# A change to a kernel

A Trainium2 kernel in raw Bass. Each change is traced through the code before it is run; then its result is given, and at the end why.

## The inputs

From the reference program:

~~~python
D_MODEL = 1024
BATCH = 1
SEQ = 256
DEPTH = 1
MEM_LEN = 256
MLA_NOPE = 128
MLA_ROPE = 64
MLA_V = 128
MLA_HEADS = D_MODEL // MLA_V
MLA_KV_RANK = 256
GLA_HEADS = 4
GLA_DK = D_MODEL // 2 // GLA_HEADS
GLA_DV = D_MODEL // GLA_HEADS
GLA_GATE_RANK = 16
GLA_GATE_NORMALIZER = 16.0
GLA_CHUNK = 64
MEM_HEADS = 4
MEM_DQK = 64
MEM_DV = D_MODEL // MEM_HEADS
N_BRANCHES = 3
D_FF = 4 * D_MODEL
ATTN_BLOCK = 128
ROPE_THETA = 10000.0
EPS = 1e-6
IN_SPLITS = (
    MLA_HEADS * (MLA_NOPE + MLA_ROPE),
    MLA_KV_RANK,
    MLA_ROPE,
    GLA_HEADS * GLA_DK,
    GLA_HEADS * GLA_DK,
    GLA_HEADS * GLA_DV,
    GLA_GATE_RANK,
    GLA_HEADS * GLA_DV,
    MEM_HEADS * MEM_DQK,
    N_BRANCHES * D_MODEL,
)
D_IN = sum(IN_SPLITS)
GRID_W = 64
CTX_LEN = 256
HEAD_DIM = 64
A_HEADS = 8
A_KV_HEADS = 2
A_GROUPS = A_HEADS // A_KV_HEADS
B_HEADS = 8
B_KV_HEADS = 2
B_GROUPS = B_HEADS // B_KV_HEADS
WINDOW = 128
BLOCK = 128
D_FF_2 = 2816
CONV_WIDTH = 3
LN_EPS = 1e-5
N_MOD = 6
def setup_inputs(seed=0):
    out = dict(first_inputs(seed))
    for name, value in second_inputs(seed + 1).items():
        if name != "x":
            out[name + "_2"] = value
    return out
def setup_inputs(seed=0):
    import zlib
    import numpy as np
    out = dict(_drawn_inputs(seed))
    spreads = {}
    factors = {'g_mix': 4.041,
     'b_gate': 8.0,
     'g_ckv': 8.0,
     'g_q_nope': 8.0,
     'g_k_nope': 8.0,
     'g_q_rope': 8.0,
     'g_k_rope': 8.0,
     'b_gla_gate': 8.0,
     'g_gla_out': 8.0,
     'g_mem': 8.0,
     'g_q_mem': 8.0,
     'g_k_mem': 8.0,
     'g_ffn': 3.334,
     'ctx_2': 8.0,
     'c_ctx_2': 6.141,
     'b_mod_2': 5.738,
     'b_in_2': 8.0,
     'attn_sink_2': 8.0,
     'q_norm_g_2': 8.0,
     'k_norm_g_2': 8.0,
     'w_branch_b_2': 2.958,
     'ln1_b_2': 2.876,
     'conv_b_2': 8.0,
     'ln2_b_2': 2.85}
    for name, (base, spread) in spreads.items():
        noise = np.random.default_rng([zlib.crc32(name.encode()), seed]).standard_normal(out[name].shape)
        drawn = base * np.exp(spread * noise) if base else spread * noise
        out[name] = jnp.asarray(drawn.astype(out[name].dtype))
    for name, factor in factors.items():
        out[name] = (out[name] * factor).astype(out[name].dtype)
    return out
~~~

## The kernel

This version passes the check below. Parts that the changes do not touch are left out, as marked.

~~~python
from contextlib import ExitStack
import numpy as np
import concourse.bass as bass
import concourse.mybir as mybir
F32 = mybir.dt.float32
F32R = mybir.dt.float32r
I32 = mybir.dt.int32
I8 = mybir.dt.int8
ALU = mybir.AluOpType
ACT = mybir.ActivationFunctionType
AX = mybir.AxisListType
P = 128
D = 1024
SEQ = 256
T = SEQ // P
KT = D // P
NEG = -1e30
EPS = 1e-6
H_MLA, NOPE, ROPE, V_MLA, KV_RANK = 8, 128, 64, 128, 256
H_GLA, DK_GLA, DV_GLA, GATE_RANK = 4, 128, 256, 16
H_MEM, DQ_MEM, DV_MEM = 4, 64, 256
# ... lines 22 to 27 left out
HEADS, KVH, HD = 8, 2, 64
# ... lines 29 to 41 left out
    def done(self, ins):
        self.n += 1
        ins.then_inc(self.sem, 1)
        self.eng.wait_ge(self.sem, self.n if self.i is None else self.n + self.per * self.i)
# ... lines 46 to 66 left out
NARROW = dict(MK0=H_MEM * DQ_MEM, AQ=GATE_RANK + H_MEM * DQ_MEM, CK=KV_RANK + ROPE)
class Plan:
    def __init__(self):
        self.no, self.unit, self.landed, self.cols = {}, {}, [], []
# ... lines 71 to 78 left out
    def bank(self, name):
        return self.no[name] % 2, self.no[name] // 2
PLAN = Plan()
# ... lines 82 to 127 left out
def pairs_t(name, n, extra={}):
    out = []
    for p in range(n):
        out += [f"{name}.PT{2 * p}", f"{name}.PT{2 * p + 1}", f"{name}.O{p}"] + extra.get(p, [])
    return out
T_USE = uses(t_names())
S_USE = uses([f"MEM.{i}" for i in range(H_MEM)] + ["gla.0.0", "gla.0.1", "gla.off"]
             + [f"gla.{s}.{t}" for s in range(1, 8) for t in range(T)]
             + [f"MLA.{i}" for i in range(H_MLA)] + [f"AB.{i}" for i in range(2 * HEADS * T)])
# ... lines 137 to 142 stand in the diff
    def __init__(self, at):
        assert at % self.LINE == 0, at
        self.at = at
# ... lines 146 to 152 left out
def hybrid_kernel(nc, a, out):
    ctx = ExitStack()
    with ctx:
        def sem(name):
            return ctx.enter_context(nc.semaphore(name))
# ... lines 158 to 164 left out
        tb = [ctx.enter_context(nc.psum_tensor(f"turned{i}", [P, COLS], F32)) for i in range(2)]
# ... lines 166 to 170 left out
        lta = [sb(f"lta_{n}", [P, KT, SEQ], F32R) for n in ("hi", "lo")]
# ... lines 172 to 199 left out
        def col(name, k=0, n=1):
            return vcol[:, ROWS[name][0] + k:ROWS[name][0] + k + n]
# ... lines 202 to 211 left out
        def ar(at, *shape):
            v = arena[:, at:at + int(np.prod(shape))]
            if len(shape) == 1:
                return v
            names = "abcd"[:len(shape)]
            return v.rearrange(f"p ({' '.join(names)}) -> p {' '.join(names)}", **dict(zip(names, shape)))
# ... lines 218 to 232 left out
        zb, ze = ar(11264, H_GLA, SEQ), ar(12288, H_GLA, SEQ)
        zflag = ar(13312, H_GLA * T, P)
        wg, aT = ar(14336, 512), ar(14848, SEQ)
        ck = ar(15360, T, 320)
        aq = ar(16000, T, 272)
        gv = ar(16544, T, D)
        gq, gk = ar(18592, T, 512), ar(19616, T, 512)
        gqd, gkd = ar(18592, H_GLA, SEQ), ar(19616, H_GLA, SEQ)
        qnT, knT = ar(15360, H_MLA, SEQ), ar(17408, H_MLA, SEQ)
        qrT, kpT = ar(19456, H_MLA // 2, SEQ), ar(20480, SEQ)
        kpe = work[:, 0, 512:768].rearrange("p (t c) -> p t c", t=T)
        room = ar(4096, T * H_MLA, NOPE)
        qh = ar(8192, T * H_MLA, NOPE + ROPE)
        kh = ar(11264, T * H_MLA, NOPE + V_MLA)[:, :, 0:NOPE]
        og_heads = ar(6144, T * H_GLA, DV_GLA)
        og_sq = probT[:].rearrange("p a b -> p (a b)").rearrange("p (h c) -> p h c", c=DV_GLA)
        memT, ctxT = ar(0, KT, SEQ), ar(8192, KT, SEQ)
        ltb = [sb(f"ltb_{n}", [P, KT, SEQ], F32R, shared) for n in ("hi", "lo")]
        last = shared.here()
        kvx = sb("kvx", [P, T, COLS], F32, shared)
        two = shared.stationary()
        msum = [work[:].rearrange("p t (j c) -> p (t j) c", c=COLS), turn]
        ff = [sb(f"ff_{n}", [P, D_FF // P, SEQ], F32R, two) for n in ("hi", "lo")]
# ... lines 256 to 260 left out
        qT = [sb(f"qT_{b}", [P, HEADS // 2, SEQ], F32, three) for b in "ab"]
        kT = [sb(f"kT_{b}", [P, KVH, 2 * SEQ], F32, three) for b in "ab"]
# ... lines 263 to 266 left out
        ym = work
# ... lines 268 to 277 left out
        t_full = [sem(f"turned_full{i}") for i in range(2)]
        t_free = [sem(f"turned_free{i}") for i in range(2)]
        s_full = [sem(f"scores_full{i}") for i in range(2)]
        s_free = [sem(f"scores_free{i}") for i in range(2)]
        lt_hi, lt_ready = sem("stationary_hi"), sem("stationary_ready")
        soft_ready = sem("maxima_ready")
        mod_landed = [sem(f"mod_landed{i}") for i in range(KT // UNIT)]
# ... lines 285 to 294 left out
        def ev(name):
            if name not in once:
                once[name] = sem(name)
            return once[name]
# ... lines 299 to 314 left out
        def keys(eng, done, br):
# ... lines 316 to 322 left out
            eng.sem_inc(ev(("kA_normed", "kB_normed")[br]), 1)
# ... lines 324 to 330 left out
                     heads(qT[1][:, t, 0:128], KVH)),
                    (heads(kvx[:, t, 256:384], KVH), stat[:, 3, 4 + 2 * t:6 + 2 * t], "k_norm_g_2",
                     heads(qT[1][:, 2 + t, 0:128], KVH)))
# ... lines 334 to 339 stand in the diff
        def rows(w, k):
            return w[k * UNIT * P:(k + 1) * UNIT * P, :].rearrange("(k p) n -> p k n", p=P)
        def loads_of(name, k):
# ... lines 343 to 363 left out
        def units_of(name):
            names = list(PLAN.unit)
            i = names.index(name)
            return (PLAN.unit[names[i + 1]] if i + 1 < len(names) else PLAN.units) - PLAN.unit[name]
        @block.sync
        def _(sp):
# ... lines 370 to 381 left out
            def panel(name):
                for k in range(units_of(name)):
                    u = PLAN.unit[name] + k
                    if k == units_of(name) - 1 and name in n_gate:
                        bias_load(name)
                    sp.wait_ge(split_ready, u + 1)
                    if name == "MK1":
                        sp.dma_start(memT[:, 2 * k:2 * k + 2, :], a["mem_t"][:, 2 * k:2 * k + 2, :])\
                          .then_inc(ev(f"memT{k}_landed"), 16)
                    if name == "DN1" and k == RING:
                        sp.wait_ge(ev("x3_residual"), 1)
                        for i, v in enumerate(("ln2_g_2", "ln2_b_2")):
                            sp.dma_start(lnrow[:, i], a[v].partition_broadcast(P)).then_inc(ev("ln2_landed"), 16)
                    if name.startswith("DN"):
                        for kk in range(UNIT):
                            r = (UNIT * k + kk) * P
                            sp.dma_start(raw[:, u % RING, kk], a["w_down_2"][r:r + P, COLS * int(name[2]):][:, 0:COLS])\
                              .then_inc(landed[u % RING], 16)
                        continue
                    for first, src in loads_of(name, k):
                        sp.dma_start(raw[:, u % RING, :, first:first + src.shape[2]], src)\
                          .then_inc(landed[u % RING], 16)
                    if name == "MK1" and k == units_of(name) - 1:
                        for t in range(T):
                            sp.dma_start(memx[:, t], a["mem"][t * P:(t + 1) * P, :]).then_inc(ev(f"mem{t}_landed"), 16)
                    if name == "MK2" and k < T:
                        sp.dma_start(x[:, k], a["x"][k * P:(k + 1) * P, :]).then_inc(ev(f"x{k}_landed"), 16)
            for name in PLAN.no:
# ... lines 410 to 436 left out
                if name == "G00":
                    b, k = T_USE["qr.1"]
                    sp.wait_ge(t_full[b], k + 1)
                    sp.dma_start(ctxT, a["ctx_t"]).then_inc(ev("ctx_landed"), 16)
                if name == "OUT1":
                    b, k = T_USE["ym.3"]
                    sp.wait_ge(t_full[b], k + 1)
# ... lines 444 to 452 left out
        def _(pool):
            order = Order(pool, pool_order)
# ... lines 455 to 478 left out
            pool.sem_inc(ev("grid_ready"), 1)
            for n, s in enumerate((64, 32, 16, 8, 4, 2, 1)):
# ... lines 481 to 486 left out
                if n < 6:
                    order.done(ins)
# ... lines 489 to 491 left out
            def mod_loads(first, n):
                with pool.Fori(first, first + n) as c:
                    for k in range(KT // UNIT):
                        pool.wait_ge(mod_free, 4 * c + k + 1)
                        pool.dma_start(wm[:, k], rows(a["w_mod_2"], k)[:, :, bass.ds(COLS * c, COLS)])\
                            .then_inc(mod_landed[k], 16)
            s, k = PLAN.bank("GQ")
            pool.wait_ge(panel_out[s], k + 2)
            mod_loads(0, 5)
            pool.wait_ge(ev("ck_normed"), 1)
            pool.wait_ge(ev("gains_landed"), 16 * len(GAIN))
            pool.wait_ge(ev("rot_ready"), 1)
            pool.wait_ge(gla_exp, 1)
            for t in range(T):
                k_rope = ck[:, t, 256:320]
                order.done(pool.tensor_tensor(k_rope, k_rope, stat[:, 3, 2 + t:3 + t].broadcast_to([P, ROPE]), ALU.mult))
                order.done(pool.tensor_tensor(k_rope, k_rope, GAIN["g_k_rope"], ALU.mult))
            rope(pool, order.done, kpe[:, :, 0:32], kpe[:, :, 32:64], ck[:, :, 256:288], ck[:, :, 288:320],
                 rot[:, 1, :, 0:32], rot[:, 0, :, 0:32], work[:, :, 768:800])
            order.done(pool.tensor_copy(kpe[:, :, 64:128], kpe[:, :, 0:64]))
            pool.sem_inc(ev("kpe_ready"), 1)
# ... lines 513 to 523 left out
            pool.sem_inc(ev("rope_turned"), 1)
# ... lines 525 to 528 left out
            for t in range(T):
                for v, _, _, square in normed(t):
                    order.done(pool.tensor_tensor(square, v, v, ALU.mult))
                pool.sem_inc(ev("ab_sq"), 1)
# ... lines 533 to 539 left out
            pool.wait_ge(t_full[b], k + 1)
# ... lines 541 to 543 left out
            pool.sem_inc(ev("qB_normed"), 1)
            pool.sem_inc(conv_free, 2)
            def conv_product(c, i=None):
# ... lines 547 to 553 left out
                pool.tensor_tensor(lo, cv[:, 2:4], hi.bitcast(F32), ALU.subtract).then_inc(conv_mul, 1)
                pool.wait_ge(conv_mul, c + 1 + 2 * d)
                pool.sem_inc(conv_free, 1)
# ... lines 557 to 563 left out
        def _(pe):
            pe.sem_inc(unit_used, RING)
            def unit(name, k, lhs, n=COLS, first_kt=None, i=None, per=0, tokens=range(T), announce=False):
                u, (s, cnt) = PLAN.unit[name] + k, PLAN.bank(name)
                du, dc = (per * i, per // 8 * i) if i is not None else (0, 0)
                kt0 = UNIT * k if first_kt is None else first_kt
                last = k == units_of(name) - 1
                if k == 0 and 0 in tokens:
                    pe.wait_ge(panel_out[s], cnt + 1 + dc)
                if 0 in tokens:
                    pe.wait_ge(split_ready, RING + u + 1 + du)
                for t in tokens:
                    for kk in range(UNIT):
                        tok = slice(t * P, (t + 1) * P)
                        pairs = [(1, whi), (0, whi), (0, wlo)]
                        for j, (part, w) in enumerate(pairs):
                            ins = pe.matmul(acc[s][:, t, 0:n], lhs[part][:, kt0 + kk, tok], w[:, u % RING, kk, 0:n],
                                            start=(k == 0 and kk == 0 and j == 0),
                                            stop=(last and kk == UNIT - 1 and j == 2))
                if T - 1 in tokens:
                    ins.then_inc(unit_used, 1)
                elif announce:
                    ins.then_inc(ev(f"{name}_first_tokens"), 1)
# ... lines 587 to 591 left out
            def panel(name, lhs, n=COLS, new=None):
                for k in range(units_of(name)):
                    if new:
                        lt_wait(new, k)
                    unit(name, k, lhs, n)
            def t_begin(name):
                b, k = T_USE[name]
                pe.wait_ge(t_free[b], k + 1)
                return tb[b], t_full[b]
# ... lines 601 to 615 left out
            def attend(name, n, scores, blocks, values, fill_a=None, fill_b=None, after=None):
# ... lines 617 to 620 left out
                for i in range(n + 1):
# ... lines 622 to 635 left out
                    if i >= 1:
                        b, k = T_USE[f"{name}.PT{i - 1}"]
                        pe.wait_ge(t_free[b], k + 2)
# ... lines 639 to 642 left out
            def attend_pairs(name, n, scores, blocks, values, fill_units, after=None, fill_rest=None):
# ... lines 644 to 651 left out
                for p in range(n):
# ... lines 653 to 663 left out
                    for e in range(2):
                        b, k = T_USE[f"{name}.PT{2 * p + e}"]
                        pe.wait_ge(t_free[b], k + 2)
# ... lines 667 to 672 left out
            def mod_panel(c):
# ... lines 674 to 677 left out
                for k in range(KT // UNIT):
# ... lines 679 to 684 left out
                    ins.then_inc(mod_free if kt < KT - 1 else full, 1)
            def mod_turn(c):
                b, k = T_USE[f"mod.{c}"]
                pe.wait_ge(t_free[b], k + 2)
# ... lines 689 to 693 left out
            def lt_wait(name, g=3):
                pe.wait_ge(lt_ready, lt_done(name, g))
            panel("MK1", ltb, new="me")
            pe.wait_ge(ev("ident_ready"), 1)
            for k in range(4):
                if k == 3:
                    pe.wait_ge(ev("h_scaled"), T)
                    turn_tokens("h", work, groups=(0, 1))
                unit("MK2", k, ltb)
            turn_tokens("h", work, groups=(2, 3))
            panel("AQ", lta, NARROW["AQ"], new="h")
            panel("GQ", lta)
            s, k = PLAN.bank("AQ")
            pe.wait_ge(panel_out[s], k + 2)
            bank, full = t_begin("aT")
            for t in range(T):
                ins = pe.transpose(bank[:, P * t:P * t + P], aq[:, t, 0:P], ident[:])
            ins.then_inc(full, 1)
            panel("CK", lta, NARROW["CK"])
            b, k = T_USE["aT"]
            pe.wait_ge(t_free[b], k + 2)
            pe.wait_ge(ev("wg_landed"), 16)
            for g in range(2):
                bank, full = t_begin(f"z.{g}")
                for j in range(2):
                    h = 2 * g + j
                    ins = pe.matmul(bank[:, 256 * j:256 * j + 256], wg[0:GATE_RANK, P * h:P * h + P],
                                    aT[0:GATE_RANK, :], start=True, stop=True)
                ins.then_inc(full, 1)
            panel("GK", lta)
            panel("MK0", ltb, 256)
            panel("V0", lta)
            for name, src in (("mqT", aq[:, :, GATE_RANK:272]), ("mkT", kvm[:, :, 0:256])):
                pe.wait_ge(ev(f"{name}_normed"), 1)
                turn_tokens(name, src, 2)
            pe.wait_ge(ev("ck_normed"), 1)
            turn_tokens("ck", ck, 2)
            for name in ("mqT", "mkT"):
                b, k = T_USE[name]
                pe.wait_ge(t_free[b], k + 2)
# ... lines 734 to 753 left out
            for g in ("gqT.0", "gqT.1", "gkT.0", "gkT.1"):
                b, k = T_USE[g]
                pe.wait_ge(t_free[b], k + 2)
# ... lines 757 to 828 left out
            for g in ("kn.2", "kn.3"):
                b, k = T_USE[g]
                pe.wait_ge(t_free[b], k + 2)
# ... lines 832 to 869 left out
            def up_turn(c, i=None):
                pe.wait_ge(up_done, c + 1 + (2 * i if i is not None else 0))
                for g in range(2):
                    b, k = T_USE[f"WU{c}.{g}"]
                    pe.wait_ge(t_free[b], k + 1 + (2 * i if i is not None else 0))
# ... lines 875 to 1024 left out
            for k in range(4):
                lt_wait("ym", k)
# ... lines 1027 to 1052 left out
            def conv_turn(c, i=None):
                s, k = PLAN.bank(f"UP{c}")
                pe.wait_ge(panel_out[s], k + 2 + (i if i is not None else 0))
                for g in range(2):
                    b, k = T_USE[f"UP{c}.{g}"]
                    pe.wait_ge(t_free[b], k + 1 + (2 * i if i is not None else 0))
# ... lines 1059 to 1062 left out
                    ins.then_inc(t_full[b], 1)
# ... lines 1064 to 1080 left out
        def _(act):
            order = Order(act, act_order)
            def split(u, i=None, per=0, landings=0):
# ... lines 1084 to 1088 left out
                act.copy(whi[:, s, :, 0:n], raw[:, s, :, 0:n]).then_inc(hi_ready, 1)
            cursor = [0]
            def ahead(pos):
                while cursor[0] < min(pos + AHEAD, PLAN.units):
                    split(cursor[0])
                    cursor[0] += 1
            def panel_wait(name, du=0):
                act.wait_ge(unit_used, RING + last_unit(name) + 1 + du)
            def evac(name, dst, n=COLS, func=ACT.Copy):
                ahead(last_unit(name) + 1)
                panel_wait(name)
                s, _ = PLAN.bank(name)
                act.activation(dst, acc[s][:, :, 0:n], func).then_inc(panel_out[s], 1)
            def lt_act(name, lt, groups=range(4), before=None):
# ... lines 1103 to 1108 stand in the diff
                        b, k = T_USE[f"{name}.{g}"]
                        act.wait_ge(t_free[b], k + 2)
                    act.copy(lt[0][:, 2 * g:2 * g + 2, :].rearrange("p a b -> p (a b)"), turn[:, g % 2])\
                        .then_inc(lt_hi, 1)
# ... lines 1113 to 1115 left out
            def t_out(name, dst, n=COLS, scale=1.0, parts=None):
                b, k = T_USE[name]
                act.wait_ge(t_full[b], k + 1)
                act.activation(dst, tb[b][0:(parts or P), 0:n], ACT.Copy, scale=scale).then_inc(t_free[b], 1)
            def attend(name, n, exps, at_scores, at_turn, blocks, after=None):
                def exp(i):
                    ahead(at_scores(i))
                    g = STEPS[name][0] + i
                    b, _ = S_USE[f"{name}.{i}"]
# ... lines 1125 to 1127 left out
                for i in range(n):
                    ahead(at_turn(i))
                    if i >= 2:
                        b, k = T_USE[f"{name}.O{i - 2}"]
                        act.wait_ge(t_full[b], k + 1)
# ... lines 1133 to 1137 left out
            def attend_pairs(name, n, exps, first, units, blocks, between=None, after=None):
                def exp(p):
                    for e in range(2):
                        i = 2 * p + e
                        g = STEPS[name][0] + i
                        b, _ = S_USE[f"{name}.{i}"]
# ... lines 1144 to 1147 left out
                for p in range(n):
                    ahead(first + units(p))
                    if p >= 1:
                        b, k = T_USE[f"{name}.O{p - 1}"]
                        act.wait_ge(t_full[b], k + 1)
                    for e in range(2):
                        t_out(f"{name}.PT{2 * p + e}", probT[:, e, 0:P * blocks], P * blocks)
                    if between:
                        between(p)
                    if p + 1 < n:
                        exp(p + 1)
                    else:
                        ahead(first + units(n))
                    if after:
                        after(p)
            act.dma_start(vcol[:], a["columns"][:, 0:96]).then_inc(ev("columns_landed"), 16)
            for g in range(4):
                lt_act("me", ltb, (g,))
                ahead(g - 2)
            for name, src, s in (("me", memx, 0), ("h", x[:], 1)):
                for t in range(T):
                    act.wait_ge(ev(f"mem{t}_landed" if name == "me" else f"x{t}_landed"), 16)
# ... lines 1170 to 1173 left out
            for name, s in (("me", 0), ("h", 1)):
                sqrt(name, stat[:, s, 2:4])
            def normed_memory(name, dst, n):
# ... lines 1177 to 1179 left out
                s, _ = PLAN.bank(name)
                for t in range(T):
                    ins = act.activation(dst[:, t], acc[s][:, t, 0:n], ACT.Copy, scale=stat[:, 0, 2 + t:3 + t])
# ... lines 1183 to 1185 left out
            lt_act("h", lta, (0, 1))
            ahead(PLAN.unit["MK2"] + 3)
            lt_act("h", lta, (2, 3))
            normed_memory("MK2", kvm[:, :, 768:1280], COLS)
            evac("AQ", aq[:], NARROW["AQ"])
            act.dma_start(wg[0:GATE_RANK, :], a["w_gla_gate"]).then_inc(ev("wg_landed"), 16)
            ahead(PLAN.unit["GQ"] + 1)
            act.wait_ge(ev("rot_arg"), 1)
            act.activation(rot[:, 0:2], rot[:, 0:2], ACT.Sin).then_inc(ev("rot_ready"), 1)
            evac("GQ", gq)
            t_out("aT", aT[0:GATE_RANK, :], 256, parts=GATE_RANK)
            evac("CK", ck, NARROW["CK"])
            act.wait_ge(ev("zb_ready"), 1)
            order.done(act.activation(ze, zb, ACT.Abs))
            ahead(PLAN.unit["GK"] + 1)
            order.done(act.activation(ze, ze, ACT.Exp, scale=-1.0))
            ahead(PLAN.unit["GK"] + 2)
            act.activation(ze, ze, ACT.Ln, bias=1.0).then_inc(ev("zln_ready"), 1)
            sqrt("ck", stat[:, 3, 0:4])
            evac("GK", gk)
            normed_memory("MK0", kvm[:, :, 0:256], 256)
            sqrt("mm", stat[:, 2, 0:16])
            evac("V0", gv[:, :, 0:COLS])
# ... lines 1209 to 1211 left out
            act.copy(ckT[0][:].rearrange("p a b -> p (a b)"), turn[:, 0]).then_inc(ev("ckT_hi"), 1)
# ... lines 1213 to 1218 left out
            def mem_after(i):
                if i == 0:
                    evac("V1", gv[:, :, COLS:2 * COLS])
                elif i < 3:
# ... lines 1223 to 1229 left out
                    if i == 1:
                        act.wait_ge(ev("columns_landed"), 16)
# ... lines 1232 to 1241 left out
            act.wait_ge(t_full[b], k + 1)
# ... lines 1243 to 1247 left out
            for s in range(1, 9):
# ... lines 1249 to 1251 left out
                act.activation(e, e, ACT.Exp).then_inc(ev("gla_expd"), 1)
# ... lines 1253 to 1281 left out
            act.wait_ge(t_free[b], k + 2)
# ... lines 1283 to 1328 left out
            def up_hi_of(c, i=None):
                d = 2 * i if i is not None else 0
                for g in range(2):
                    b, k = T_USE[f"WU{c}.{g}"]
                    act.wait_ge(t_full[b], k + 1 + d)
                    ft = 4 * c + 2 * g
                    dst = ff[0][:, ft:ft + 2, :] if i is None else ff[0][:, bass.ds(8 * i + ft, 2), :]
                    act.copy(dst.rearrange("p a b -> p (a b)"), tb[b][:]).then_inc(up_hi, 1)
            def up_relu(c, i=None):
                s, _ = PLAN.bank(f"WU{c}")
# ... lines 1339 to 1380 left out
            def ab_exps(i, slot, row, bank):
# ... lines 1382 to 1385 left out
                return act.activation(prob[:, slot, :], bank[:], ACT.Exp, bias=soft[:, row, 2:3],
                                      scale=HD ** -0.5, accum_out=soft[:, row, 4:5])
# ... lines 1388 to 1404 left out
            def oab_hi(g):
                b, k = T_USE[f"AB.O{AB_SPAN * (g + 1) - 1}"]
                act.wait_ge(t_free[b], k + 2)
                act.copy(ltb[0][:, 2 * g:2 * g + 2, :], oabT[:, 2 * g:2 * g + 2, :]).then_inc(lt_hi, 1)
# ... lines 1409 to 1423 left out
            def x3_turned(t, g):
                n = 2 * t + g
                b, k = T_USE[f"x3.{n}"]
                if n < 3:
                    act.wait_ge(t_full[b], k + 1)
                    if n >= 2:
                        act.wait_ge(lt_ready, lt_done("x3", n - 2))
# ... lines 1431 to 1434 left out
                    ins.then_inc(t_free[b], 1)
                act.wait_ge(t_free[b], k + 2)
                act.copy(ltb[0][:, 4 * g:4 * g + 4, P * t:P * t + P], turn[:, n % 2].rearrange("p (j s) -> p j s", j=4))\
                    .then_inc(lt_hi, 1)
# ... lines 1439 to 1451 left out
            def conv_of(c, i=None):
# ... lines 1453 to 1455 left out
                for j in range(4):
                    b, k = T_USE[f"UP{c}.{j // 2}"]
                    act.wait_ge(t_full[b], k + 1 + 2 * d)
                    act.activation(cv[:, j], tb[b][:, 256 * (j % 2):256 * (j % 2) + 256], ACT.Identity,
                                   bias=tap[:, 3, j:j + 1], scale=tap[:, 1, j:j + 1]).then_inc(conv_lin, 1)
                b, k = T_USE[f"UP{c}.0"]
                act.wait_ge(t_free[b], k + 2 + 2 * d)
                act.activation(sig[:], cv[:, 0:2], ACT.Sigmoid).then_inc(conv_sig, 1)
            def conv_hi(c, i=None):
# ... lines 1465 to 1467 left out
                act.copy(dst, conv[c % 2][:, 2:4]).then_inc(ev("conv_hi"), 1)
            def upv_out(c, i=None):
                s, _ = PLAN.bank(f"UP{c}")
                panel_wait(f"UP{c}", 8 * i if i is not None else 0)
                act.copy(upv[c % 2][:], acc[s][:]).then_inc(panel_out[s], 1)
# ... lines 1473 to 1489 left out
        def _(dve):
            order = Order(dve, dve_order)
            done = order.done
            for s in panel_out + t_free + s_free:
                dve.sem_inc(s, 1)
            dve.sem_inc(split_ready, RING)
            dve.sem_inc(mod_free, KT // UNIT)
            dve.sem_inc(bias_used, 2)
# ... lines 1498 to 1504 left out
            def ahead(pos):
                while cursor[0] < min(pos + AHEAD, PLAN.units):
                    split(cursor[0])
                    cursor[0] += 1
# ... lines 1509 to 1519 left out
            def biased(name, dst):
                p, n = panel_wait(name), n_gate[name]
                twice = (n // 2 + 1) + (1 if n % 2 == 0 and n >= n_gate["CX"] else 0)
                dve.wait_ge(bias_landed[n % 2], 16 * twice)
                frees(name, dve.tensor_tensor(dst, p[:], bias[:, n % 2].unsqueeze(1).broadcast_to([P, T, COLS]),
# ... lines 1525 to 1530 stand in the diff
                                      lt[0][:, 2 * g:2 * g + 2, :].bitcast(F32).rearrange("p a b -> p (a b)"),
                                      ALU.subtract).then_inc(lt_ready, 1)
                for g in groups:
                    b, k = T_USE.get(f"{name}.{g}", (0, 0))
                    src = tb[b] if sent is None else sent[:, 2 * g:2 * g + 2, :].rearrange("p a b -> p (a b)")
                    if lt_done(name, g) > 2:
                        dve.wait_ge(lt_ready, lt_done(name, g) - 2)
                    if name not in LT_SENT:
                        dve.wait_ge(t_full[b], k + 1)
                    elif name == "me":
                        dve.wait_ge(ev(f"memT{g}_landed"), 16)
# ... lines 1542 to 1552 left out
                    ins.then_inc(t_free[b] if sent is None else ev(f"{name}_scaled"), 1)
# ... lines 1554 to 1562 left out
            def squares(src, scratch, dst):
                done(dve.tensor_tensor(scratch, src, src, ALU.mult))
                done(dve.tensor_reduce(dst, scratch, AX.X, ALU.add))
# ... lines 1566 to 1570 left out
            def mod_row(c):
                b, k = T_USE[f"mod.{c}"]
                dve.wait_ge(t_full[b], k + 1)
                dve.tensor_copy(modrow[:], tb[b][0:STRIP_ROWS, :]).then_inc(t_free[b], 1)
                dve.sem_inc(mod_free, 1)
            def mod_sum_tile(total, kt, c):
# ... lines 1577 to 1583 left out
                if kt % UNIT == UNIT - 1:
                    dve.sem_inc(mod_free, 1)
                if kt == KT - 1:
                    dve.sem_inc(mod_sum, 1)
            def mod_sums(c, pos):
                n = c - MOD_CTX
                if n >= MOD_LOOP + 2:
                    b, k = T_USE[f"mod.{c - 2}"]
                    dve.wait_ge(t_full[b], k + 1)
# ... lines 1593 to 1596 left out
            def mod_out(c):
                b, k = T_USE[f"mod.{c}" if c >= MOD_CTX else f"modt.{c}"]
                dve.wait_ge(t_full[b], k + 1)
# ... lines 1600 to 1602 left out
                dve.tensor_tensor(modc[:, 4 * c:4 * c + 4], m[:, :, 0], col("b_mod_2", 4 * c, 4), ALU.add)\
                    .then_inc(t_free[b], 1)
                dve.wait_ge(t_free[b], k + 2)
            def attend(name, n, maxima, sums, weigh, at_scores, at_turn, after=None):
# ... lines 1607 to 1613 left out
                for i in range(n + 1):
# ... lines 1615 to 1621 left out
                    if i >= 1:
                        b, k = T_USE[f"{name}.O{i - 1}"]
                        dve.wait_ge(t_full[b], k + 1)
                        weigh(i - 1, soft[:, (STEPS[name][0] + i - 1) % 4, 8:10], tb[b]).then_inc(t_free[b], 1)
                    if after:
                        after(i)
            def attend_pairs(name, n, maxima, sums, weigh, first, units, after=None, early_sums=False,
# ... lines 1629 to 1644 left out
                for p in range(n):
# ... lines 1646 to 1655 left out
                    dve.wait_ge(t_full[b], k + 1)
                    weigh(p, rows_of(p), tb[b]).then_inc(t_free[b], 1)
                    if after:
                        after(p)
            dve.wait_ge(ev("columns_landed"), 16)
# ... lines 1661 to 1666 left out
            for name, s in (("me", 0), ("h", 1)):
                inverse(name, stat[:, s, 2:4])
                if name == "me":
                    dve.sem_inc(ev("me_inverse"), 1)
# ... lines 1671 to 1680 left out
            ahead(PLAN.unit["GQ"])
            evacuated("AQ")
            views = []
            for t in range(T):
                views.append((aq[:, t, GATE_RANK:272].rearrange("p (h c) -> p h c", c=DQ_MEM), stat[:, 2, 4 * t:4 * t + 4],
                              "g_q_mem"))
            for t in range(T):
                views.append((kvm[:, t, 0:256].rearrange("p (h c) -> p h c", c=DQ_MEM),
                              stat[:, 2, 8 + 4 * t:12 + 4 * t], "g_k_mem"))
            b, k = T_USE["h.3"]
            dve.wait_ge(t_full[b], k + 1)
            scratch = work[:, 0, 0:256].rearrange("p (h c) -> p h c", c=DQ_MEM)
            for v, s, _ in views[:T]:
                squares(v, scratch, s)
            ahead(PLAN.unit["GQ"] + 1)
            dve.wait_ge(ev("grid_ready"), 1)
            done(dve.tensor_reduce(strips[:], ident[:].rearrange("p (g c) -> p c g", g=STRIPS)[:, 0:2, :], AX.X, ALU.add))
            dve.wait_ge(ev("pos_landed"), 16)
            done(dve.tensor_copy(stat[:, 7, 6:8], stat[:, 7, 4:6].bitcast(I32)))
            done(dve.tensor_copy(stat[:, 7, 8:9], stat[:, 7, 2:3].bitcast(I32)))
            freq = ar(13568, 64)
            for t in range(T):
                for first, n, p in ((0, 32, stat[:, 7, 6 + t:7 + t]), (32, 16, stat[:, 7, t:t + 1]),
                                    (48, 16, stat[:, 7, 8:9])):
                    done(dve.tensor_scalar(angle[:, t, first:first + n], freq[:, first:first + n], p, None, ALU.mult))
            magic = 1.5 * 2.0 ** 23
            done(dve.tensor_scalar(turns, angle, float(1 / (2 * np.pi)), magic, ALU.mult, ALU.add))
            done(dve.tensor_scalar(turns, turns, magic, None, ALU.subtract))
            rest = 2 * np.pi
            for bits in (5, 14, 23, 60):
                part = float(np.float32(np.floor(rest * 2.0 ** bits) / 2.0 ** bits)) if bits < 60 else \
                    float(np.float32(rest))
                rest -= part
                done(dve.scalar_tensor_tensor(angle, turns, -part, angle, ALU.mult, ALU.add))
            pi = float(np.nextafter(np.float32(np.pi), np.float32(0)))
            done(dve.tensor_scalar(rot[:, 0], angle, pi, -pi, ALU.min, ALU.max))
            done(dve.scalar_tensor_tensor(turns, rot[:, 0], -1.0, rot[:, 0], ALU.mult, ALU.max))
            dve.tensor_scalar(rot[:, 1], turns, -1.0, float(np.pi / 2), ALU.mult, ALU.add)\
                .then_inc(ev("rot_arg"), 1)
            ahead(PLAN.unit["CK"])
            done(dve.memset(zflag, 1.0))
            done(dve.memset(zflag[:, :, 0:1], 0.0))
            ahead(PLAN.unit["GK"])
            for g in range(2):
                b, k = T_USE[f"z.{g}"]
                dve.wait_ge(t_full[b], k + 1)
                for j in range(2):
                    ins = dve.tensor_scalar(zb[:, 2 * g + j, :], tb[b][:, 256 * j:256 * j + 256],
                                            col("b_gla_gate", 2 * g + j), None, ALU.add)
                ins.then_inc(t_free[b], 1)
                dve.wait_ge(t_free[b], k + 2)
            dve.sem_inc(ev("zb_ready"), 1)
            evacuated("CK")
            for t in range(T):
                squares(ck[:, t:t + 1, 0:256], work[:, t:t + 1, 0:256], stat[:, 3, t:t + 1])
                squares(ck[:, t:t + 1, 256:320], work[:, t:t + 1, 0:64], stat[:, 3, 2 + t:3 + t])
            done(var(stat[:, 3, 0:2], KV_RANK))
            var(stat[:, 3, 2:4], ROPE).then_inc(ev("ck_var"), 1)
            ahead(PLAN.unit["GK"] + 2)
            dve.wait_ge(ev("zln_ready"), 1)
            done(dve.scalar_tensor_tensor(zb, zb, 0.0, ze, ALU.min, ALU.subtract))
            done(dve.tensor_scalar(zb, zb, 1.0 / 16.0, None, ALU.mult))
# ... lines 1743 to 1746 left out
            inverse("ck", stat[:, 3, 0:4])
            for t in range(T):
                done(dve.tensor_scalar(ck[:, t, 0:256], ck[:, t, 0:256], stat[:, 3, t:t + 1], None, ALU.mult))
            dve.sem_inc(ev("ck_normed"), 1)
# ... lines 1751 to 1758 left out
            for i, (v, s, gain) in enumerate(views):
                done(dve.tensor_tensor(v, v, spread(s, DQ_MEM), ALU.mult))
                done(dve.tensor_tensor(v, v, GAIN[gain].unsqueeze(1).broadcast_to([P, H_MEM, DQ_MEM]), ALU.mult))
                if i % 2 == 1:
                    ahead(PLAN.unit["V0"] + 2 + i // 2)
                    dve.sem_inc(ev(("mqT_normed", "mkT_normed")[i // 2]), 1)
            ahead(PLAN.unit["V1"])
            b, k = T_USE["ck"]
            dve.wait_ge(t_full[b], k + 1)
# ... lines 1768 to 1770 left out
            ins.then_inc(t_free[b], 1)
            dve.wait_ge(t_free[b], k + 2)
            dve.sem_inc(ev("ck_turned"), 1)
# ... lines 1774 to 1789 left out
            def mem_after(i):
                if 1 <= i < 3:
# ... lines 1792 to 1799 left out
                    if i == 1:
                        dve.wait_ge(ev("c_sig"), 1)
                        done(dve.tensor_tensor(sic[:], sic[:], vcol[:, ROWS["c_2"][0]:ROWS["c_2"][0] + 16], ALU.mult))
                        dve.sem_inc(ev("sic_ready"), 1)
            def gate_in_psum(name):
# ... lines 1805 to 1809 left out
                dve.sem_inc(bias_used, 1)
# ... lines 1811 to 1868 left out
            for g in ("gqT.0", "gqT.1", "gkT.0", "gkT.1"):
                b, k = T_USE[g]
                dve.wait_ge(t_free[b], k + 2)
# ... lines 1872 to 1974 left out
            def up_lo(c, i=None):
                for g in range(2):
                    b, _ = T_USE[f"WU{c}.{g}"]
# ... lines 1978 to 2182 left out
            def conv_taps(c, i=None):
                d, cv = i if i is not None else 0, conv[c % 2]
                for pair in range(2):
                    b, _ = T_USE[f"UP{c}.{pair}"]
# ... lines 2187 to 2254 left out
def build(nc, shapes):
    views = {}
    for name, (shape, dt) in shapes.items():
        v = nc.dram_tensor(f"in_{name}", shape, dt, kind="ExternalInput").ap()
        views[name] = v[0] if len(shape) > 1 and shape[0] == 1 else v
# ... lines 2260 to 2269 left out
~~~

## The check

Each version is built for the chip and then run in the instruction-level simulator with its race detector on. The run must end, and the outputs must be finite and agree with the reference within bounds. A version can fail by a data race, a semaphore race, a deadlock, NaN or inf, wrong values, a read of memory that it has not written, or a refusal by the build. The simulator fills memory that was never written with NaN and refuses most reads of bytes that still belong to an earlier tile.

## Change 1, to the kernel above

~~~diff
--- before.py
+++ after.py
@@ -137,6 +137,7 @@
 COLUMNS = (("g_mem", 8), ("g_mix", 8), ("g_ffn", 8), ("g_ckv", 2), ("c_2", 8), ("c_ctx_2", 8),
            ("g_q_nope", 1), ("g_k_nope", 1), ("b_gla_gate", 4), ("b_mod_2", 48))
 LT_SENT = ("me", "hc")
+LT_DIRECT = ("me", "h", "y", "h2", "ym")
 LT_ORDER = ["me", "h", "y", "hc", "h2", "x2", "oab", "ym", "x3"]
 class Room:
     LINE, END, TILE, FIRST = 64, 229344, 512, 128
@@ -334,6 +335,12 @@
         BIASED = ["G20", "G21", "G10", "G11", "G00", "G01", "CX"] + [f"IN{c}" for c in range(7)]
         STEPS = {"MEM": (0, H_MEM), "MLA": (H_MEM, H_MLA), "AB": (H_MEM + H_MLA, 2 * HEADS * T)}
         n_gate = {n: i for i, n in enumerate(BIASED)}
+        lt_gain = {"me": ("g_mem", 0, 8), "h": ("g_mix", 0, 8), "h2": ("g_ffn", 0, 8)}
+        def lt_source(name, g):
+            b, k = T_USE.get(f"{name}.{g}", (0, 0))
+            if name == "me":
+                return memT[:, 2 * g:2 * g + 2, :].rearrange("p a b -> p (a b)")
+            return tb[b][:]
         def lt_done(name, g=3):
             return 4 * LT_ORDER.index(name) + g + 1
         block = ctx.enter_context(nc.Block())
@@ -1103,6 +1110,22 @@
                 for g in groups:
                     if before:
                         before(g)
+                    if name in LT_DIRECT:
+                        if name == "me":
+                            act.wait_ge(ev(f"memT{g}_landed"), 16)
+                        else:
+                            b, k = T_USE[f"{name}.{g}"]
+                            act.wait_ge(t_full[b], k + 1)
+                        if name not in lt_gain:
+                            act.copy(lt[0][:, 2 * g:2 * g + 2, :].rearrange("p a b -> p (a b)"), lt_source(name, g))\
+                                .then_inc(lt_hi, 1)
+                            continue
+                        for kk in range(2):
+                            c = 2 * g + kk
+                            ins = act.activation(lt[0][:, c, :], lt_source(name, g)[:, 256 * kk:256 * kk + 256], ACT.Copy,
+                                                 scale=col(*lt_gain[name])[:, c:c + 1])
+                        ins.then_inc(lt_hi, 1)
+                        continue
                     if name in LT_SENT:
                         act.wait_ge(ev(f"{name}_scaled"), g + 1)
                     else:
@@ -1525,6 +1548,29 @@
                                               ALU.add))
                 dve.sem_inc(bias_used, 1)
             def lt_dve(name, lt, scale=None, shift=None, groups=range(4), between=None, sent=None):
+                def low_direct(g):
+                    b, k = T_USE.get(f"{name}.{g}", (0, 0))
+                    dve.wait_ge(lt_hi, lt_done(name, g))
+                    if name not in lt_gain:
+                        ins = dve.tensor_tensor(lt[1][:, 2 * g:2 * g + 2, :].rearrange("p a b -> p (a b)"), lt_source(name, g),
+                                                lt[0][:, 2 * g:2 * g + 2, :].bitcast(F32).rearrange("p a b -> p (a b)"),
+                                                ALU.subtract)
+                    else:
+                        for kk in range(2):
+                            c = 2 * g + kk
+                            ins = dve.scalar_tensor_tensor(lt[1][:, c, :], lt_source(name, g)[:, 256 * kk:256 * kk + 256],
+                                                           scale[:, c:c + 1], lt[0][:, c, :].bitcast(F32),
+                                                           ALU.mult, ALU.subtract)
+                    ins.then_inc(lt_ready, 1)
+                if name in LT_DIRECT:
+                    for g in groups:
+                        low_direct(g)
+                        if between:
+                            between(g)
+                        if f"{name}.{g}" in T_USE:
+                            dve.wait_ge(lt_ready, lt_done(name, g))
+                            dve.sem_inc(t_free[T_USE[f"{name}.{g}"][0]], 1)
+                    return
                 def low(g):
                     dve.wait_ge(lt_hi, lt_done(name, g))
                     dve.tensor_tensor(lt[1][:, 2 * g:2 * g + 2, :].rearrange("p a b -> p (a b)"), turn[:, g % 2],
~~~

### Trace

1. The diff, hunk by hunk.
 - `LT_DIRECT` is added: five stationary names; `LT_ORDER` is unchanged.
 - `lt_gain` and `lt_source` are added: they read `vcol` through `col`, and `memT` or PSUM `tb[b]`.
 - `lt_act`: for direct names ScalarE writes `lt[0]` straight from `memT` or `tb[b]`. It waits on `memT{g}_landed` or `t_full[b]` and increments `lt_hi`. The gain names pass a `[P, 1]` scale from `vcol`.
 - `lt_dve`: `low_direct` writes `lt[1]` from the source and `lt[0]`, waits on `lt_hi`, increments `lt_ready`, and then increments `t_free` by a plain `sem_inc`. The pass through `turn` is bypassed for these names.

2. Shapes and legality. For `me`, g = 0, `lt_source` is `[128, 512]`. kk = 0 takes columns 0 to 255 into `lt[0][:, 0, :]`, and kk = 1 takes 256 to 511 into `lt[0][:, 1, :]`. For g = 3, c is 6 and 7, inside the 8 columns of `col("g_mem", 0, 8)`. A Copy with a `[P, 1]` scale is legal: `normed_memory` uses `scale=stat[:, 0, 2 + t:3 + t]` in the same call. The VectorE form has one tensor from PSUM or SBUF and one from SBUF, so at most one PSUM tensor input, as the Trainium skill's PSUM page requires. All operands start at partition 0. This closes.

3. Semaphore counts. `lt_done("me", 0)` is 1 and `lt_done("me", 3)` is 4; `lt_done("h", 0)` is 5. Each direct group gives one `lt_hi` (on the second activation for gain names) and one `lt_ready`. ScalarE is a strict FIFO by the PSUM page, so the increment on kk = 1 follows kk = 0. The counts agree with `lt_done`, and PE's `lt_wait` still sees four steps per name.

4. Can a PSUM bank be released too soon? For `h.0`, ScalarE waits `t_full[b] >= k + 1` and reads `tb[b]`. VectorE waits `lt_hi >= 5`, so its read follows ScalarE's read. Then `dve.wait_ge(lt_ready, lt_done(name, g))` waits for VectorE's own read to complete before `dve.sem_inc(t_free[...], 1)`. PE refills only after `pe.wait_ge(t_free[b], k + 1)` in `t_begin`. The two readers of one bank never overlap within a group, and the next use of that bank needs the release. No bank conflict arises here.

5. Does VectorE still read `memT` after it lands? The old wait on `memT{g}_landed` in `lt_dve` is skipped by the `return`. ScalarE waits `act.wait_ge(ev(f"memT{g}_landed"), 16)` before its reads, and VectorE waits for the resulting `lt_hi`. The order is transitive, so `memT` is covered.

6. Which waits left with the old ScalarE path? For `me` it was `act.wait_ge(ev(f"{name}_scaled"), g + 1)`. That increment came from VectorE, whose program has `dve.wait_ge(ev("columns_landed"), 16)` standing before its stationary work. So the removed wait also ordered ScalarE after the arrival of `vcol`, but before the change ScalarE had no need to read `vcol` there.

7. Who writes `vcol` before the first new read? The ScalarE program has these neighbouring lines, with nothing left out between them:
 `act.dma_start(vcol[:], a["columns"][:, 0:96]).then_inc(ev("columns_landed"), 16)`
 `for g in range(4):` then `lt_act("me", ltb, (g,))`.
 In the first trip g = 0, `before` is None, so the first instructions after the issue are `act.wait_ge(ev("memT0_landed"), 16)` and two activations with `scale=col("g_mem", 0, 8)[:, 0:1]` and `[:, 1:2]`. These read `vcol` bytes that the DMA writes.

8. Does issue on the same ScalarE queue order the DMA before the activation? The Trainium skill's DMA page says that the ordering a kernel has is the completion semaphore: only the full 16 means that the data has landed. The DMA moves its data asynchronously on the shared engines after the sequencer issues it. The FIFO of ScalarE concerns its engine instructions, not the transfer's writes. Issue order gives nothing.

9. Does `memT0_landed` carry the missing order? It comes from SP's `sp.dma_start(memT[:, 2 * k:2 * k + 2, :], ...)` for panel MK1, preceded by `sp.wait_ge(split_ready, u + 1)`. VectorE opens with `dve.sem_inc(split_ready, RING)`, before its own `columns_landed` wait, so for the first ring of units SP can issue without any dependence on `vcol`. Two DMAs from different queues are not ordered, even though they share the engines. SP's lines 370 to 381 are left out; no printed line makes SP wait for `columns_landed`.

10. Middle and last trips. At g = 1, `ahead(-1)` has issued nothing and the read is columns 2 and 3 of the gain, after `memT1_landed`. At g = 3 it is columns 6 and 7. No trip has a wait on `columns_landed` on ScalarE. The printed one, `act.wait_ge(ev("columns_landed"), 16)`, stands in `mem_after` at i = 1, far later. VectorE waits for the columns before its own `scale[:, c:c + 1]` read, but it sits behind ScalarE in this exchange: `low_direct` waits for `lt_hi`, so VectorE cannot order ScalarE's first read.

11. The later gain names: `h` and `h2` read `g_mix` and `g_ffn` from `vcol`. By then VectorE's progress, which follows `columns_landed`, feeds waits such as those behind `sqrt`; the lines of that helper are left out, so this is not decided here. It would come after the fault of step 7 anyway.

12. `turn` reuse by remaining names: `hc` is still in `LT_SENT` and not direct, and its guard `dve.wait_ge(lt_ready, lt_done(name, g) - 2)` is counted in the same sequence, so the direct names' increments keep it meaningful. The first `hc` group waits for a count reached by `y`, which no longer touches `turn`. Nothing is lost there.

13. Could a deadlock come first? ScalarE's `me` groups need `memT` landings, which need the initial `split_ready` credit; VectorE follows from `lt_hi`, and PE from `lt_ready`. The chain has no cycle in the printed lines.

14. Weighing. The new scale operand on ScalarE reads `vcol` with no wait for the DMA that fills it. That holds on every schedule, since no semaphore links the two. The small columns transfer is issued at the start and may well land in time; the missing order is reported in either case. The forecast is a data race on `vcol` between the columns DMA and the first `me` activation, with a read of unwritten memory as the less likely form.

Verdict before the run: it fails with a data race (chance of passing: 5 in 100).

### Result

The version failed with a data race.

~~~text
RaceCondition: Single-core race (core 0)
READ(vcol_58) without proper synchronization with prior op WRITE(vcol_58) that updates columns_landed to 16, but this READ only waited on columns_landed >= 0. The prior op is SDMA packets on HWDGE queue of Activation (qActDynamicHW) engines 0,1,2,3,4,5,6,7,8,9,10,11,12,13,14,15 (#0 on engine 0).
Prior Instruction I-5508 : ACT DMACopy out=[dt.float32@vcol_58_set:[[96, 128], [1, 96]]] in=[dt.float32@in_columns_set:[[288, 128], [1, 96]]] queue=qActDynamicHW mode=Copy oob_is_err=True cce_op=AluOpType.bypass single_packet=False ant_dge_precooked=True  update:S[columns_landed]+=16
Current Instruction I-5510 : ACT Activation wait:S[memT0_landed]>=16 out=[dt.float32r@ltb_hi_81_set:[[2048, 128], [1, 256]]] in=[dt.float32@arena_77_set:[[20736, 128], [1, 256]], 0, dt.float32@vcol_58_set:[[96, 128], [1, 1]], 0] func=ActivationFunctionType.Copy 
~~~

## Trying a fix

Step 7 found this. I-5508 is the `vcol` load that raises `columns_landed` to 16; I-5510 is the activation at g = 0, kk = 0, which waits only for `memT0_landed` >= 16. One wait after the load's issue covers `me`, `h` and `h2` alike.

~~~diff
--- before.py
+++ after.py
@@ -1185,4 +1185,5 @@
                         after(p)
             act.dma_start(vcol[:], a["columns"][:, 0:96]).then_inc(ev("columns_landed"), 16)
+            act.wait_ge(ev("columns_landed"), 16)
             for g in range(4):
                 lt_act("me", ltb, (g,))
~~~

The wait for the full 16 stands before every gain read on ScalarE, and the load it waits for depends on nothing, so no cycle appears. No count or space total changes, and the later wait in `mem_after` stays harmless. The remaining risk is a second fault in left-out callers, such as a scale given for `y` or `ym` or an unexpected user of `turn`; a pass is the likelier outcome. Chance of passing: 80 in 100.

The patched version read memory that it had not written, or went out of bounds.

~~~text
RuntimeError: Attempt to read data for sbuf tensor arena_77 (id: 34) accessed memory that's potentially conflicting with
  - ltb_hi_81 (line 161, 
~~~

### A second try, on top of the first

The race on `vcol` is gone, so the first cause held; a second fault that it hid now shows. The message, cut after `line 161,`, refuses a read of `arena_77` in bytes that `ltb_hi_81` holds. `memT` is `ar(0, KT, SEQ)`, 2048 words from 0, as many as `ltb_hi`; `room` starts at 4096, past both halves, so `ltb_hi` likely lies on `memT`. Before, VectorE copied group g into `turn` before `lt[0]` was written, so overwriting `memT` did no harm. Now ScalarE writes `lt[0]` from `memT`, and `low_direct` reads `memT` again after `lt_hi`, over lost bytes. The name `me` in `LT_DIRECT` set it off. The source must outlive the high half: `turn` provides that, while moving `memT` would rest on left-out placements. The other four names read PSUM, outside this overlap.

~~~diff
--- before.py
+++ after.py
@@ -138,5 +138,5 @@
            ("g_q_nope", 1), ("g_k_nope", 1), ("b_gla_gate", 4), ("b_mod_2", 48))
 LT_SENT = ("me", "hc")
-LT_DIRECT = ("me", "h", "y", "h2", "ym")
+LT_DIRECT = ("h", "y", "h2", "ym")
 LT_ORDER = ["me", "h", "y", "hc", "h2", "x2", "oab", "ym", "x3"]
 class Room:
~~~

`me` returns to its proven path: `memT{g}_landed`, `me_scaled`, then `lt_hi` and `lt_ready` once per group, so `lt_done` still counts four steps. `h`, `y`, `h2` and `ym` stay direct from PSUM, where nothing overwrites the source before `t_free`. The remaining risk is a third fault in their left-out callers, for example a scale or another waiter on `turn`; a pass remains more likely than not. Chance of passing: 80 in 100.

The patched version passed the check.

The run of the first try bears out the wait, since it no longer reports the race on `vcol`. The pass is of both edits together; the second was not run alone, and the patched version was not run on a chip. Taking `me` out of `LT_DIRECT` cures the overwrite and gives up one of five direct names; its entries in `lt_gain` and `lt_source` are now unused. The second try guessed at the left-out placements. With `me` back on `me_scaled`, the added wait is likely more order than needed: if VectorE scales `me` behind its own wait for the columns, as the left-out lines suggest, `me_scaled` already orders ScalarE after the load before it reads a gain for `h`.

## Why change 1 failed

Two rules decide the case. The first is in the DMA page of the Trainium skill: only the full 16 means that all the data has landed, and the ordering a kernel has is that semaphore, not the order of issue. Before the change, ScalarE did not read the gain for `me`: VectorE applied it, behind its own wait for the columns.

The second concerns shared bytes. A source that is read twice must stay intact until the second read, and semaphores that order the two reads do not help if a write to the same bytes stands between them. Before the change, `turn` held the scaled copy, so `memT` was read once per group, ahead of the write to `lt[0]`. That `ltb` lies on `memT` is likely: the placement lines are left out and the cut message does not name the reading instruction, but the refused read and the pass after `me` left the direct path agree with it.

On a chip, the first fault could scale with stale bytes, and the second would form the low half from bytes already replaced by the high half, giving wrong values; neither was run there.

The trace in hindsight. The forecast of the first failure was right, and steps 7 and 8 decided it. A second fault lay behind it, which the trace did not find. Step 5 concludes "`memT` is covered", but it checks only that the data has landed; that the write of `lt[0]` may destroy `memT` before VectorE reads it is not considered.

Step 10 has one false line: "At g = 1, `ahead(-1)` has issued nothing". The call before the g = 1 trip is `ahead(-2)`, since `ahead(g - 2)` runs after `lt_act` at g = 0, and whether it issues a split depends on `AHEAD`, which is not printed. The finding does not depend on it.

Step 6 rests partly on left-out lines between VectorE's wait and its scaling, and step 9 on SP's left-out opening lines; the message settles that no order reached the read. Step 11's doubt about the later gains is removed in the patched version, where the wait precedes every `lt_act`.

To carry over. When an operand moves to an engine that had not read that buffer before, check that this engine itself waits, directly or through a chain, for the full completion count of the DMA that fills it; having issued that DMA is not such a wait. When a change removes a staging copy, check also that no destination written before the last read of the source shares its bytes.
